# A change to a kernel

A Trainium2 kernel in Tile for eight cores. Each change is traced through the code before it is run; then its result is given, and at the end why.

## The inputs

From the reference program:

~~~python
D_MODEL = 1024
BATCH = 1
SEQ = 2048
DEPTH = 1
LRU_HEADS = 16
LRU_HEAD_DIM = 64
D_LRU = LRU_HEADS * LRU_HEAD_DIM
SC_GROUPS = 8
SC_GROUP_DIM = 64
D_SC = SC_GROUPS * SC_GROUP_DIM
D_MIX = D_LRU + D_SC
D_IN = 2 * D_LRU + 3 * D_SC
LRU_CONV_WIDTH = 4
SC_CONV_WIDTH = 3
RG_C = 8.0
D_FF = 3 * D_MODEL
FFN_CONV_WIDTH = 3
EPS = 1e-6
kernel_name = "hymba_style_rglru_shortconv_convffn"
_drawn_inputs = setup_float32
def setup_float32(seed: int = 0) -> dict:
    key = jax.random.key(0)
    ks = jax.random.split(key, 20)
    f32 = jnp.float32
    res_scale = (2.0 * DEPTH) ** -0.5
    x = jax.random.normal(ks[0], (BATCH, SEQ, D_MODEL), f32)
    norm1_g = 1.0 + 0.02 * jax.random.normal(ks[1], (DEPTH, D_MODEL), f32)
    w_in = jax.random.normal(ks[2], (DEPTH, D_MODEL, D_IN), f32) * D_MODEL ** -0.5
    lru_conv_w = jax.random.normal(ks[3], (DEPTH, LRU_CONV_WIDTH, D_LRU), f32) * LRU_CONV_WIDTH ** -0.5
    lru_conv_b = 0.02 * jax.random.normal(ks[4], (DEPTH, D_LRU), f32)
    lru_wa = jax.random.normal(ks[5], (DEPTH, LRU_HEADS, LRU_HEAD_DIM, LRU_HEAD_DIM), f32) * LRU_HEAD_DIM ** -0.5
    lru_ba = 0.02 * jax.random.normal(ks[6], (DEPTH, D_LRU), f32)
    lru_wx = jax.random.normal(ks[7], (DEPTH, LRU_HEADS, LRU_HEAD_DIM, LRU_HEAD_DIM), f32) * LRU_HEAD_DIM ** -0.5
    lru_bx = 0.02 * jax.random.normal(ks[8], (DEPTH, D_LRU), f32)
    u = jax.random.uniform(ks[9], (DEPTH, D_LRU), f32, minval=0.9, maxval=0.999)
    a0 = u ** (1.0 / RG_C)
    lru_lambda = jnp.log(a0) - jnp.log1p(-a0)
    sc_conv_w = jax.random.normal(ks[10], (DEPTH, SC_CONV_WIDTH, D_SC), f32) * SC_CONV_WIDTH ** -0.5
    w_out = jax.random.normal(ks[11], (DEPTH, D_MIX, D_MODEL), f32) * D_MIX ** -0.5 * res_scale
    norm2_g = 1.0 + 0.02 * jax.random.normal(ks[12], (DEPTH, D_MODEL), f32)
    w_up = jax.random.normal(ks[13], (DEPTH, D_MODEL, 2 * D_FF), f32) * D_MODEL ** -0.5
    ffn_conv_w = jax.random.normal(ks[14], (DEPTH, FFN_CONV_WIDTH, 2 * D_FF), f32) * FFN_CONV_WIDTH ** -0.5
    w_down = jax.random.normal(ks[15], (DEPTH, D_FF, D_MODEL), f32) * D_FF ** -0.5 * res_scale
    final_g = 1.0 + 0.02 * jax.random.normal(ks[16], (D_MODEL,), f32)
    return {"x": x, "norm1_g": norm1_g, "w_in": w_in, "lru_conv_w": lru_conv_w,
            "lru_conv_b": lru_conv_b, "lru_wa": lru_wa, "lru_ba": lru_ba, "lru_wx": lru_wx,
            "lru_bx": lru_bx, "lru_lambda": lru_lambda, "sc_conv_w": sc_conv_w, "w_out": w_out,
            "norm2_g": norm2_g, "w_up": w_up, "ffn_conv_w": ffn_conv_w, "w_down": w_down,
            "final_g": final_g}
def setup_float32(seed=0):
    import zlib
    import numpy as np
    out = dict(_drawn_inputs(seed))
    spreads = {}
    factors = {'norm1_g': 3.493,
     'lru_ba': 55.859,
     'lru_bx': 57.883,
     'norm2_g': 17.363,
     'final_g': 8.176,
     'lru_conv_b': 5.713}
    for name, (base, spread) in spreads.items():
        noise = np.random.default_rng([zlib.crc32(name.encode()), seed]).standard_normal(out[name].shape)
        drawn = base * np.exp(spread * noise) if base else spread * noise
        out[name] = __import__('jax').numpy.asarray(drawn.astype(out[name].dtype))
    for name, factor in factors.items():
        out[name] = (out[name] * factor).astype(out[name].dtype)
    return out
def setup_inputs():
    return {k: jnp.asarray(v).astype(jnp.bfloat16) for k, v in setup_float32(0).items()}
~~~

## The kernel

This version passes the check below.

~~~python
import numpy as np
from contextlib import ExitStack
import concourse.bass as bass
from concourse import mybir
from concourse.masks import make_identity
from concourse.libnrt import PhysicalAddress
from concourse.replica_groups import get_dma_mask_from_physical, logical_to_physical_core_id
BF = mybir.dt.bfloat16
F32 = mybir.dt.float32
ACTF = mybir.ActivationFunctionType
OP = mybir.AluOpType
EPS = 1e-6
NB = 10
NW = 8
GS = 6
WS = 0
def input_shard_spec():
    return {"x": (None, ("core_a", "core_b", "hbm"), None)}
def kernel(tc, ins, outs):
    nc = tc.nc
    out = outs[0]
    x = ins["x"]
    groups = [list(range(8))]
    V, S, G, T = nc.vector, nc.scalar, nc.gpsimd, nc.tensor
    blk_np = np.kron(np.eye(3, dtype=np.float32), np.ones((8, 8), np.float32))
    blk_dram = nc.inline_tensor(blk_np, name="blk_tab")
    with tc.sbuf_pool(name="const", bufs=1) as cp, \
         tc.sbuf_pool(name="ring", bufs=NB) as ring, \
         tc.sbuf_pool(name="act", bufs=1) as ap_, \
         tc.psum_pool(name="ps", bufs=8) as pp:
        def ps(shape, dt=F32):
            return pp.tile(shape, dt, tag="ps", name="ps")
        eng = mybir.EngineType
        ms = ExitStack()
        ms.enter_context(tc.manual_schedule(engines={eng.PE, eng.Activation, eng.DVE, eng.Pool, eng.SP}))
        epst = cp.tile([128, 1], F32, name="epst")
        V.memset(epst[:], EPS)
        S.preload_act_table_set("natural_log_exp_and_others")
        junkw = cp.tile([128, 512], BF, name="junkw")
        V.memset(junkw[:], 0.0)
        ones = cp.tile([128, 128], BF, name="ones")
        V.memset(ones[:], 1.0)
        WG = cp.tile([128, 2, 8, 128], BF, name="WG")
        V.memset(WG[:], 0.0)
        mtab = cp.tile([128, 8], F32, name="mtab")
        V.memset(mtab[:], 1.0)
        V.memset(mtab[:, 0:1], 0.0)
        ss1 = cp.tile([128, 2, 2], F32, name="ss1")
        warm = cp.tile([128, 1], F32, name="warm")
        x0 = cp.tile([128, 1024], BF, name="x0")
        x1t = cp.tile([128, 1024], BF, name="x1t")
        xl = cp.tile([24, 128], BF, name="xl")
        idm = cp.tile([24, 24], BF, name="idm")
        evh = cp.tile([24, 8, 128], BF, name="evh")
        nc.sync.dma_start(out=x0[:], in_=x[0, 0:128, :])
        nc.sync.dma_start(out=xl[:], in_=x[0, 253:256, :].rearrange("t (d q) -> (t d) q", q=128))
        S.dma_start(out=x1t[:], in_=x[0, 128:256, :])
        p_act = nc.scalar.partition_id()
        p_dve = nc.vector.partition_id()
        def rows(a):
            return a.flatten().rearrange("(r q) -> r q", q=128)
        P0 = cp.tile([16, 128], BF, name="P0")
        P1 = cp.tile([56, 128], BF, name="P1")
        P2 = cp.tile([100, 128], BF, name="P2")
        P3 = cp.tile([72, 128], BF, name="P3")
        ident = cp.tile([128, 128], BF, name="ident")
        identf = cp.tile([128, 128], F32, name="identf")
        blk = cp.tile([24, 24], F32, name="blk")
        make_identity(nc, ident[:])
        G.dma_start(out=P0[0:8, :], in_=rows(ins["norm1_g"][:, :]))
        G.dma_start(out=P0[8:16, :], in_=rows(ins["lru_lambda"][:, :]))
        nc.sync.dma_start(out=blk[:], in_=blk_dram[:, :])
        every = ap_.tile([128, 128], F32, name="every")
        stT = ap_.tile([16, 128], F32, name="stT")
        xst = ExitStack()
        xcc = xst.enter_context(tc.collective(replica_groups=groups, shared_outs=[evh[:], every[:]], sems=2))
        inc = xcc.remote_dma_broadcast_einops(evh[:], xl[:], remote_sem=xcc.sems[1], repeat="R p f -> S p R f")
        nc.sync.dma_start(out=P1[0:32, :], in_=rows(ins["lru_conv_w"][0, :, :]))
        nc.sync.dma_start(out=P1[32:40, :], in_=rows(ins["lru_conv_b"][:, :]))
        nc.sync.dma_start(out=P1[40:48, :], in_=rows(ins["lru_ba"][:, :]))
        nc.sync.dma_start(out=P1[48:56, :], in_=rows(ins["lru_bx"][:, :]))
        make_identity(nc, identf[:])
        xcc.wait_inc(xcc.sems[1], inc, acquire=[evh[:]])
        wup_ps = ps([128, 512])
        g1 = cp.tile([128, 16], F32, name="g1")
        tpg = ps([128, 1024], BF)
        for i in range(NW):
            if i == 7:
                T.transpose(out=tpg[:, 0:16], in_=P0[:], identity=ident[0:16, 0:16])
            T.matmul(out=wup_ps[:], lhsT=ones[:], rhs=junkw[:], start=True, stop=True)
        def load_gates():
            for gi, nme in enumerate(["lru_wa", "lru_wx"]):
                wv = ins[nme][0].rearrange("(c t) i j -> t i c j", t=2)
                for t2 in range(2):
                    nc.sync.dma_start(out=WG[64 * t2:64 * t2 + 64, gi, :, 64 * t2:64 * t2 + 64], in_=wv[t2])
        fw = rows(ins["ffn_conv_w"][0, :, :])
        def chunk_in(w, c0, parts=1, between=None):
            t = ring.tile([128, 8, 512], BF, tag="w", name="w")
            src = w[0].rearrange("(k p) n -> p k n", p=128)[:, :, c0:c0 + 512]
            kk = 512 // parts
            for i in range(parts):
                nc.sync.dma_start(out=t[:, :, i * kk:(i + 1) * kk], in_=src[:, :, i * kk:(i + 1) * kk])
                if i == 0 and between:
                    between()
            return t
        def chunk_row(w, r0):
            t = ring.tile([128, 4, 1024], BF, tag="w", name="w")
            src = w[0][r0:r0 + 512, :].rearrange("(k p) n -> p k n", p=128)
            nc.sync.dma_start(out=t[:], in_=src)
            return t
        nc.sync.dma_start(out=P2[0:12, :], in_=rows(ins["sc_conv_w"][0, :, :]))
        win = {}
        for n, c0 in enumerate([0, 2560, 512, 3072, 2048, 1024, 1536]):
            win[c0] = chunk_in(ins["w_in"], c0, parts=2 if n < 3 else 1)
            if n == 0:
                load_gates()
            if n == 2:
                nc.sync.dma_start(out=P2[12:20, :], in_=rows(ins["norm2_g"][:, :]))
                nc.sync.dma_start(out=P2[20:92, :], in_=fw[0:72, :])
                nc.sync.dma_start(out=P3[:], in_=fw[72:144, :])
                nc.sync.dma_start(out=P2[92:100, :], in_=rows(ins["final_g"][:].unsqueeze(0)))
        wout = {c: chunk_row(ins["w_out"], c * 512) for c in (2, 0)}
        wup = {}
        wdn = []
        def load_up():
            wout[1] = chunk_row(ins["w_out"], 512)
            for c in range(6):
                wup[c] = chunk_in(ins["w_up"], c * 512)
                wup[c + 6] = chunk_in(ins["w_up"], 3072 + c * 512)
            wdn.extend(chunk_row(ins["w_down"], c * 512) for c in range(6))
        hT = ap_.tile([128, 8, 259], BF, name="hT")
        with tc.sbuf_pool(name="nrm", bufs=1) as np_:
            junk = np_.tile([128, 1024], BF, name="junk")
            junk2 = np_.tile([128, 1024], BF, name="junk2")
            rs1 = cp.tile([128, 2], F32, name="rs1")
            ssum = cp.tile([128, 2], F32, name="ssum")
            ssh = cp.tile([24, 1], F32, name="ssh")
            rsh = cp.tile([24, 1], F32, name="rsh")
            sp = cp.tile([128, 8], F32, name="sp")
            nat = cp.tile([128, 8], F32, name="nat")
            ch = cp.tile([128, 1, 8], F32, name="ch")
            xns = [np_.tile([128, 1024], BF, name="xn0"), np_.tile([128, 1024], BF, name="xn1")]
            xnh = np_.tile([24, 128], BF, name="xnh")
            def ssq(c):
                xx = (x0, x1t)[c]
                S.activation(out=junk[:, 0:512], in_=xx[:, 0:512], func=ACTF.Square, accum_out=ss1[:, c, 0:1])
                V.scalar_tensor_tensor(out=junk2[:, 0:512], in0=xx[:, 512:1024], scalar=1.0, in1=xx[:, 512:1024],
                                       op0=OP.mult, op1=OP.mult, accum_out=ss1[:, c, 1:2])
            def rsq(o, i, n):
                S.activation(out=o, in_=i, func=ACTF.Ln, scale=1.0 / 1024, bias=epst[0:n, :])
                S.activation(out=o, in_=o, func=ACTF.Exp, scale=-0.5)
            def ln(o, i, n):
                S.activation(out=o, in_=i, func=ACTF.Ln, scale=1.0 / 1024, bias=epst[0:n, :])
            def ex(o):
                S.activation(out=o, in_=o, func=ACTF.Exp, scale=-0.5)
            shp = ps([128, 512])
            ssq(0)
            V.tensor_add(ssum[:, 0:1], ss1[:, 0, 0:1], ss1[:, 0, 1:2])
            ssq(1)
            V.tensor_add(ssum[:, 1:2], ss1[:, 1, 0:1], ss1[:, 1, 1:2])
            V.tensor_copy(g1[:], tpg[:, 0:16])
            V.tensor_scalar(out=idm[:], in0=ident[0:24, 0:24], scalar1=mtab[0:24, bass.ds(p_dve, 1)], scalar2=None, op0=OP.mult)
            for i in range(2):
                T.matmul(out=wup_ps[:], lhsT=ones[:], rhs=junkw[:], start=True, stop=True)
            ln(rs1[:, 0:1], ssum[:, 0:1], 128)
            ex(rs1[:, 0:1])
            ln(rs1[:, 1:2], ssum[:, 1:2], 128)
            ex(rs1[:, 1:2])
            V.tensor_scalar(out=xns[0][:], in0=x0[:], scalar1=rs1[:, 0:1], scalar2=None, op0=OP.mult)
            V.tensor_scalar(out=xns[1][:], in0=x1t[:], scalar1=rs1[:, 1:2], scalar2=None, op0=OP.mult)
            slot = evh[:, bass.ds((p_act + 7) % 8, 1), :].rearrange("p r q -> p (r q)")
            S.activation(out=nat[:], in_=g1[:, 8:16], func=ACTF.Abs)
            S.activation(out=junk[0:24, 0:128], in_=slot, func=ACTF.Square, accum_out=ssh[:])
            S.activation(out=nat[:], in_=nat[:], func=ACTF.Exp, scale=-1.0)
            tps = [ps([128, 2, 512], BF) for _ in range(5)]
            where = [(0, 0), (0, 1), (1, 0), (1, 1), (2, 0), (2, 1), (3, 0), (4, 0)]
            for c in range(2):
                for d in range(8):
                    b, e = where[d]
                    T.transpose(out=tps[b][:, e, c * 128:c * 128 + 128], in_=xns[c][:, d * 128:(d + 1) * 128],
                                identity=ident[:])
                if c == 0:
                    T.matmul(out=shp[0:24, 0:1], lhsT=blk[:], rhs=ssh[:], start=True, stop=True)
            ln(rsh[:], shp[0:24, 0:1], 24)
            S.activation(out=nat[:], in_=nat[:], func=ACTF.Ln, bias=1.0)
            ex(rsh[:])
            S.activation(out=xnh[:], in_=slot, func=ACTF.Copy, scale=rsh[:])
            T.matmul(out=shp[:, 64:88], lhsT=xnh[:], rhs=idm[:], start=True, stop=True)
            for d in range(8):
                b, e = where[d]
                if d in (4, 5, 7):
                    S.activation(out=hT[:, d, 3:259], in_=tps[b][:, e, 0:256], func=ACTF.Copy, scale=g1[:, d:d + 1])
                else:
                    V.tensor_scalar(out=hT[:, d, 3:259], in0=tps[b][:, e, 0:256], scalar1=g1[:, d:d + 1], scalar2=None,
                                    op0=OP.mult)
                if d == 7:
                    S.activation(out=sp[:], in_=g1[:, 8:16], func=ACTF.Relu, scale=-1.0)
                if d == 1:
                    V.tensor_tensor(out=hT[:, :, 0:3], in0=shp[:, 64:88].rearrange("p (t d) -> p d t", d=8),
                                    in1=g1[:, 0:8].unsqueeze(2).to_broadcast([128, 8, 3]), op=OP.mult)
        V.tensor_tensor(out=sp[:], in0=sp[:], in1=nat[:], op=OP.add)
        V.tensor_scalar(out=ch[:, 0, :], in0=sp[:], scalar1=-4.0, scalar2=None, op0=OP.mult)
        par = cp.tile([128, 56], F32, name="par")
        tp = ps([128, 1024], BF)
        T.transpose(out=tp[:, 0:56], in_=P1[:], identity=ident[0:56, 0:56])
        V.tensor_copy(par[:], tp[:, 0:56])
        def lw(i, ct): return par[:, i * 8 + ct:i * 8 + ct + 1]
        def lb(ct): return par[:, 32 + ct:33 + ct]
        par2 = cp.tile([128, 172], F32, name="par2")
        def sw(i, ct): return par2[:, i * 4 + ct:1 + i * 4 + ct]
        def g2(d): return par2[:, 12 + d:13 + d]
        def FWQ(i, ft):
            q = 20 + i * 48 + ft
            return q + 8 if q >= 92 else q
        def fwc(i, ft):
            q = FWQ(i, ft)
            return par2[:, q:q + 1]
        hb = cp.tile([128, 16], F32, name="hb")
        V.tensor_scalar(out=hb[:], in0=par[:, 40:56], scalar1=0.5, scalar2=None, op0=OP.mult)
        def zmm(col, q0):
            w = win[(col // 512) * 512]
            cc = col % 512
            pt = ps([128, 512])
            n = 259 - q0
            for i, k in enumerate((0, 1, 4, 2, 3, 5, 6, 7)):
                T.matmul(out=pt[:, 0:n], lhsT=w[:, k, cc:cc + 128], rhs=hT[:, k, q0:259], start=(i == 0), stop=(i == 7))
            return pt
        y = ap_.tile([128, 12, 256], BF, name="y")
        xb1 = ap_.tile([128, 8, 256], BF, name="xb1")
        with tc.sbuf_pool(name="lru", bufs=1, reuse_waits="tile") as lp, \
                tc.sbuf_pool(name="lru2", bufs=3, reuse_waits="tile") as lp2:
            xc = lp.tile([128, 8, 256], BF, name="xc")
            av = lp.tile([128, 8, 256], F32, name="av")
            th = lp.tile([128, 8, 256], F32, name="th")
            bv = lp.tile([128, 8, 256], BF, name="bv")
            gel = lp.tile([128, 8, 256], BF, name="gel")
            sr = lp.tile([128, 8], F32, name="sr")
            st = lp.tile([128, 16], F32, name="st")
            trh = lp.tile([128, 8, 256], F32, name="trh")
            csb = lp.tile([128, 4, 258], BF, name="csb")
            tt_ = lp.tile([128, 4, 258], BF, name="tt_")
            bsb = lp.tile([128, 4, 256], BF, name="bsb")
            zp, rp, ip, tr, ti, la = {}, {}, {}, {}, {}, {}
            pq = []
            def pool_fill(n):
                for _ in range(min(n, len(pq))):
                    pq.pop(0)()
            def conv(ct, fill=()):
                fill = list(fill) + [lambda: None] * 2
                t0 = lp2.tile([128, 256], F32, name="t0")
                z = zp.pop(ct)
                S.activation(out=t0[:], in_=z[:, 3:259], func=ACTF.Identity, scale=lw(3, ct), bias=lb(ct))
                t1 = lp2.tile([128, 256], F32, name="t1")
                V.scalar_tensor_tensor(out=t1[:], in0=z[:, 2:258], scalar=lw(2, ct), in1=t0[:], op0=OP.mult, op1=OP.add)
                fill[0]()
                t2 = lp2.tile([128, 256], F32, name="t2")
                V.scalar_tensor_tensor(out=t2[:], in0=z[:, 1:257], scalar=lw(1, ct), in1=t1[:], op0=OP.mult, op1=OP.add)
                fill[1]()
                V.scalar_tensor_tensor(out=xc[:, ct, :], in0=z[:, 0:256], scalar=lw(0, ct), in1=t2[:], op0=OP.mult, op1=OP.add)
            def gates(ct):
                rp[ct] = ps([128, 512])
                T.matmul(out=rp[ct][:, 0:256], lhsT=WG[:, 0, ct, :], rhs=xc[:, ct, :], start=True, stop=True)
                ip[ct] = ps([128, 512])
                T.matmul(out=ip[ct][:, 0:256], lhsT=WG[:, 1, ct, :], rhs=xc[:, ct, :], start=True, stop=True)
                S.activation(out=trh[:, ct, :], in_=rp.pop(ct)[:, 0:256], func=ACTF.Tanh, scale=0.5, bias=hb[:, ct:ct + 1],
                             accum_out=sr[:, ct:ct + 1])
                ti[ct] = lp2.tile([128, 256], BF, name="ti")
                S.activation(out=ti[ct][:], in_=ip.pop(ct)[:, 0:256], func=ACTF.Tanh, scale=0.5, bias=hb[:, 8 + ct:9 + ct])
                la[ct] = lp2.tile([128, 256], F32, name="la")
                G.tensor_scalar(out=la[ct][:], in0=trh[:, ct, :], scalar1=1.0, scalar2=ch[:, 0, ct:ct + 1], op0=OP.add, op1=OP.mult)
                pool_fill(2)
            def decay(ct):
                S.activation(out=av[:, ct, :], in_=la[ct][:], func=ACTF.Exp)
                S.activation(out=th[:, ct, :], in_=la.pop(ct)[:], func=ACTF.Tanh, scale=-0.5)
            def drive_a(ct):
                V.scalar_tensor_tensor(out=bv[:, ct, :], in0=ti.pop(ct)[:], scalar=1.0, in1=xc[:, ct, :], op0=OP.add, op1=OP.mult)
            def drive_b(ct):
                V.scalar_tensor_tensor(out=bv[:, ct, :], in0=av[:, ct, :], scalar=1.0, in1=bv[:, ct, :], op0=OP.add, op1=OP.mult)
            cps, xps, bps, c0s = {}, {}, {}, {}
            def sc_mm(ct, which):
                if which == 0:
                    cps[ct] = zmm(2560 + ct * 128, 1)
                elif which == 1:
                    xps[ct] = zmm(3072 + ct * 128, 1)
                else:
                    bps[ct] = zmm(2048 + ct * 128, 3)
            def sc_c(ct):
                S.activation(out=csb[:, ct, :], in_=cps.pop(ct)[:, 0:258], func=ACTF.Copy)
            def sc_x(ct):
                V.tensor_tensor(out=tt_[:, ct, :], in0=xps.pop(ct)[:, 0:258], in1=csb[:, ct, :], op=OP.mult)
            def sc_conv(ct):
                c0 = lp.tile([128, 256], F32, name=f"c0_{ct}")
                c1 = lp2.tile([128, 256], F32, name="c1")
                c0s[ct] = c0
                pq.extend([
                    lambda: G.tensor_scalar(out=c0[:], in0=tt_[:, ct, 0:256], scalar1=sw(0, ct), scalar2=0.0, op0=OP.mult, op1=OP.add),
                    lambda: G.tensor_scalar(out=c1[:], in0=tt_[:, ct, 1:257], scalar1=sw(1, ct), scalar2=0.0, op0=OP.mult, op1=OP.add),
                    lambda: G.tensor_add(c0[:], c0[:], c1[:]),
                    lambda: G.tensor_scalar(out=c1[:], in0=tt_[:, ct, 2:258], scalar1=sw(2, ct), scalar2=0.0, op0=OP.mult, op1=OP.add),
                    lambda: G.tensor_add(c0[:], c0[:], c1[:]),
                ])
            def sc_y(ct):
                G.tensor_tensor(out=y[:, 8 + ct, :], in0=bsb[:, ct, :], in1=c0s.pop(ct)[:], op=OP.mult)
            def sc_b(ct):
                S.activation(out=bsb[:, ct, :], in_=bps.pop(ct)[:, 0:256], func=ACTF.Copy)
            def zl(i):
                zp[i] = zmm(i * 128, 0)
            def lag(i):
                return [lambda: drive_a(i), lambda: drive_b(i)] if i >= 0 else ()
            zl(0)
            zl(1)
            conv(0)
            S.preload_act_table_set("exp_and_others")
            zl(2)
            conv(1)
            zl(3)
            conv(2)
            gates(0)
            decay(0)
            sc_mm(0, 0)
            conv(3, lag(0))
            gates(1)
            sc_c(0)
            decay(1)
            sc_mm(1, 0)
            sc_mm(2, 0)
            zl(4)
            conv(4, lag(1))
            gates(2)
            sc_c(1)
            decay(2)
            sc_mm(3, 0)
            zl(5)
            conv(5, lag(2))
            gates(3)
            sc_c(2)
            decay(3)
            tpp = ps([128, 1024], BF)
            T.transpose(out=tpp[:, 0:100], in_=P2[:], identity=ident[0:100, 0:100])
            T.transpose(out=tpp[:, 100:172], in_=P3[:], identity=ident[0:72, 0:72])
            V.tensor_copy(par2[:], tpp[:, 0:172])
            zl(6)
            conv(6, lag(3))
            gates(4)
            sc_c(3)
            decay(4)
            zl(7)
            sc_mm(0, 1)
            sc_x(0)
            sc_conv(0)
            conv(7, lag(4))
            gates(5)
            decay(5)
            sc_mm(1, 1)
            sc_x(1)
            sc_conv(1)
            gates(6)
            decay(6)
            sc_mm(2, 1)
            sc_mm(3, 1)
            gates(7)
            decay(7)
            drive_a(5)
            s1 = lp.tile([128, 8], F32, name="s1")
            drive_a(6)
            drive_b(5)
            drive_a(7)
            V.scalar_tensor_tensor(out=s1[:], in0=sr[:], scalar=256.0, in1=ch[:, 0, :], op0=OP.add, op1=OP.mult)
            drive_b(6)
            drive_b(7)
            for ct in (2, 3):
                sc_x(ct)
                sc_conv(ct)
            S.activation(out=st[:, 0:8], in_=s1[:], func=ACTF.Exp)
            thb = lp.tile([128, 8, 256], BF, name="thb")
            for c0, c1 in ((0, 2), (2, 5), (5, 8)):
                S.activation(out=thb[:, c0:c1, :], in_=th[:, c0:c1, :], func=ACTF.Sqrt, scale=0.25)
            S.activation(out=warm[:], in_=th[:, 7, 0:1], func=ACTF.Gelu_apprx_tanh)
            for ct in range(4):
                sc_mm(ct, 2)
                sc_b(ct)
            pool_fill(99)
            for ct in range(4):
                sc_y(ct)
            def drive_c(ct):
                V.tensor_tensor(out=bv[:, ct, :], in0=bv[:, ct, :], in1=thb[:, ct, :], op=OP.mult)
            def scan1(ct):
                V.tensor_tensor_scan(out=trh[:, ct, 0:256], data0=av[:, ct, 0:256], data1=bv[:, ct, 0:256], initial=0.0,
                                     op0=OP.mult, op1=OP.add)
            drive_c(0)
            for ct in range(8):
                if ct < 7:
                    drive_c(ct + 1)
                scan1(ct)
            V.tensor_copy(st[:, 8:16].unsqueeze(2), trh[:, :, 255:256])
            def gate(ct):
                gp = zmm(1024 + ct * 128, 3)
                S.activation(out=gel[:, ct, :], in_=gp[:, 0:256], func=ACTF.Gelu_apprx_tanh)
            for ct in range(GS):
                gate(ct)
            def xtr(c):
                xx = (x0, x1t)[c]
                xp = ps([128, 8, 128], BF)
                for d in range(8):
                    T.transpose(out=xp[:, d, :], in_=xx[:, d * 128:(d + 1) * 128], identity=ident[:])
                return xp
            xp0 = xtr(0)
            stp = ps([128, 512])
            T.transpose(out=stp[0:16, 0:128], in_=st[:], identity=identf[:])
            V.tensor_copy(stT[:], stp[0:16, 0:128])
            recv = xcc.sems[0]
            inc = xcc.remote_dma_broadcast_einops(every[:].rearrange_multi_partition("(r p) f -> r p f", r=8), stT[:],
                                                  remote_sem=recv, repeat="R p f -> S R p f")
            xcc.wait_inc(recv, inc, acquire=[every[:]])
            xst.close()
            gatet = lp.tile([16, 1], F32, name="gatet")
            nc.sync.dma_start(out=gatet[:], in_=every[112:128, 0:1])
            load_up()
            xT = lp.tile([128, 8, 256], BF, name="xT")
            for ct in range(GS, 8):
                gate(ct)
            S.activation(out=xT[:, :, 0:128], in_=xp0[:], func=ACTF.Copy)
            xp1 = xtr(1)
            V.tensor_copy(xT[:, :, 128:256], xp1[:])
            wps = [ps([128, 512]) for _ in range(7)]
            def wsc(ks, ds_):
                for k in ks:
                    for d in ds_:
                        T.matmul(out=wps[d][:, 0:256], lhsT=wout[2][:, k, d * 128:(d + 1) * 128], rhs=y[:, 8 + k, :],
                                 start=(k == 0), stop=False)
            wsc(range(WS), range(7))
            evp = ps([128, 512])
            T.transpose(out=evp[:, 0:128], in_=every[:], identity=identf[:])
            AA = lp.tile([128, 8, 9], F32, name="AA")
            HH = lp.tile([128, 8, 9], F32, name="HH")
            V.memset(AA[:], 0.0)
            V.memset(HH[:], 0.0)
            ev = evp[:, 0:128].rearrange("p (r s c) -> p s c r", r=8, s=2)
            V.tensor_copy(AA[:, :, 1:9], ev[:, 0])
            V.tensor_copy(HH[:, :, 1:9], ev[:, 1])
            CC = lp.tile([128, 72], F32, name="CC")
            V.tensor_tensor_scan(out=CC[:], data0=AA[:].rearrange("p a b -> p (a b)"),
                                 data1=HH[:].rearrange("p a b -> p (a b)"), initial=0.0, op0=OP.mult, op1=OP.add)
            car = lp.tile([128, 8], F32, name="car")
            V.tensor_copy(car[:].unsqueeze(2), CC[:].rearrange("p (a b) -> p a b", b=9)[:, :, bass.ds(p_dve, 1)])
            wsc(range(WS, 4), range(7))
            wps.append(ps([128, 512]))
            wsc(range(4), [7])
            for ct in range(8):
                hs = lp2.tile([128, 256], BF, name="hs")
                V.tensor_tensor_scan(out=hs[:], data0=av[:, ct, :], data1=bv[:, ct, :], initial=car[:, ct:ct + 1],
                                     op0=OP.mult, op1=OP.add)
                V.tensor_tensor(out=y[:, ct, :], in0=hs[:], in1=gel[:, ct, :], op=OP.mult)
            for k in range(6):
                for d in range(8):
                    T.matmul(out=wps[d][:, 0:256], lhsT=wout[k // 4][:, k % 4, d * 128:(d + 1) * 128], rhs=y[:, k, :],
                             start=False, stop=False)
            for d in range(8):
                for k in (6, 7):
                    T.matmul(out=wps[d][:, 0:256], lhsT=wout[1][:, k % 4, d * 128:(d + 1) * 128], rhs=y[:, k, :],
                             start=False, stop=(k == 7))
            x1g = ap_.tile([128, 8, 256], BF, name="x1g")
            sq = ap_.tile([128, 8, 256], BF, name="sq")
            S.activation(out=warm[:], in_=epst[:], func=ACTF.Abs_reciprocal_sqrt)
            for d in range(8):
                V.tensor_tensor(out=xb1[:, d, :], in0=wps[d][:, 0:256], in1=xT[:, d, :], op=OP.add)
                S.activation(out=x1g[:, d, :], in_=xb1[:, d, :], func=ACTF.Copy, scale=g2(d))
                if d % 2 == 0:
                    G.tensor_tensor(out=sq[:, d, :], in0=xb1[:, d, :], in1=xb1[:, d, :], op=OP.mult)
                else:
                    V.tensor_tensor(out=sq[:, d, :], in0=xb1[:, d, :], in1=xb1[:, d, :], op=OP.mult)
        ms.close()
        ssp = ps([128, 512])
        for d in range(8):
            T.matmul(out=ssp[:, 0:256], lhsT=ones[:], rhs=sq[:, d, :], start=(d == 0), stop=(d == 7))
        rs2 = ap_.tile([128, 256], F32, name="rs2")
        S.activation(out=rs2[:], in_=ssp[:, 0:256], func=ACTF.Abs_reciprocal_sqrt, scale=1.0 / 1024, bias=epst[:])
        h2 = ap_.tile([128, 8, 256], BF, name="h2")
        for d in range(8):
            V.tensor_tensor(out=h2[:, d, :], in0=x1g[:, d, :], in1=rs2[:], op=OP.mult)
        with tc.sbuf_pool(name="ffn", bufs=3, reuse_waits="tile") as fp, tc.sbuf_pool(name="fin", bufs=1, reuse_waits="tile") as fin:
            gT = fin.tile([128, 24, 256], BF, name="gT")
            ub = fin.tile([128, 2, 48, 2], F32, name="ub")
            ubr = fin.tile([128, 8, 96], F32, name="ubr")
            fw3 = fin.tile([128, 3, 48], F32, name="fw3")
            for i in range(3):
                for h in range(2):
                    G.tensor_copy(fw3[:, i, 24 * h:24 * h + 24], par2[:, FWQ(i, 24 * h):FWQ(i, 24 * h) + 24])
            def upmm(col, src):
                w = wup[col // 512]
                cc_ = col % 512
                pt = ps([128, 512])
                for k in range(8):
                    T.matmul(out=pt[:, 0:256], lhsT=w[:, k, cc_:cc_ + 128], rhs=src[:, k, :], start=(k == 0), stop=(k == 7))
                return pt
            for f in range(24):
                raw = f < 2
                us = [upmm(hf * 3072 + f * 128, x1g if raw else h2) for hf in range(2)]
                if raw:
                    for hf in range(2):
                        sc_ = fp.tile([128, 512], F32, name="us")
                        V.tensor_tensor(out=sc_[:, 0:256], in0=us[hf][:, 0:256], in1=rs2[:], op=OP.mult)
                        us[hf] = sc_
                a0, a1, res = [], [], []
                for hf in range(2):
                    a0.append(fp.tile([128, 256], F32, name=f"a0_{hf}"))
                    S.activation(out=a0[hf][:, 2:256], in_=us[hf][:, 2:256], func=ACTF.Copy, scale=fwc(2, hf * 24 + f))
                    if raw:
                        S.activation(out=ub[:, 0, hf * 24 + f, :], in_=us[hf][:, 0:2], func=ACTF.Copy)
                        S.activation(out=ub[:, 1, hf * 24 + f, :], in_=us[hf][:, 254:256], func=ACTF.Copy)
                    else:
                        S.activation(out=ub[:, :, hf * 24 + f, :],
                                     in_=us[hf][:, 0:508].rearrange("p (a b) -> p a b", b=254)[:, :, 0:2], func=ACTF.Copy)
                for hf in range(2):
                    a1.append(fp.tile([128, 256], F32, name=f"a1_{hf}"))
                    V.scalar_tensor_tensor(out=a1[hf][:, 2:256], in0=us[hf][:, 1:255], scalar=fwc(1, hf * 24 + f),
                                           in1=a0[hf][:, 2:256], op0=OP.mult, op1=OP.add)
                for hf in range(2):
                    res.append(fp.tile([128, 256], BF, name=f"a2_{hf}"))
                    V.scalar_tensor_tensor(out=res[hf][:, 2:256], in0=us[hf][:, 0:254], scalar=fwc(0, hf * 24 + f),
                                           in1=a1[hf][:, 2:256], op0=OP.mult, op1=OP.add)
                gg = fp.tile([128, 256], BF, name="gg")
                S.activation(out=gg[:, 2:256], in_=res[0][:, 2:256], func=ACTF.Gelu_apprx_tanh)
                G.tensor_tensor(out=gT[:, f, 2:256], in0=gg[:, 2:256], in1=res[1][:, 2:256], op=OP.mult)
            dfg = fin.tile([128, 8, 128], BF, name="dfg")
            for d in range(8):
                G.tensor_scalar(out=dfg[:, d, :], in0=ident[:], scalar1=par2[:, 92 + d:93 + d], scalar2=0.0,
                                op0=OP.mult, op1=OP.add)
            p_sp = nc.sync.partition_id()
            pieces = [(128, 128, 4), (0, 80, 5), (80, 48, 6)]
            points = {(0, 1): {21: 1}, (1, 0): {7: 2}, (1, 1): {12: 1}, (2, 0): {6: 2}}
            NP = len(pieces)
            evs = []
            for p, (_, n, _) in enumerate(pieces):
                if p < 2:
                    evs.append([ring.tile([128, 4, 1024], BF, tag="w", name="w") for _ in range(2)])
                else:
                    evs.append([fin.tile([n, 3, 1024], BF, name=f"evn{p}"), fin.tile([n, 4, 1024], BF, name=f"evf{p}")])
            ev_aps = [e[:] for pair in evs for e in pair]
            ms.enter_context(tc.manual_schedule(engines={eng.PE, eng.Activation, eng.DVE, eng.Pool, eng.SP}))
            with tc.collective(replica_groups=groups, shared_outs=ev_aps + [ubr[:]], sems=2 * NP + 1) as cc:
                pend = []
                def flush(k=None):
                    for _ in range(len(pend) if k is None else min(k, len(pend))):
                        pend.pop(0)()
                def down(acc, f, ds_, d0, t0, n, start, stop):
                    for j, d in enumerate(ds_):
                        T.matmul(out=acc[:, (d - d0) * n:(d - d0 + 1) * n],
                                 lhsT=wdn[f // 4][:, f % 4, d * 128:(d + 1) * 128], rhs=gT[:, f, t0:t0 + n],
                                 start=start and j == 0, stop=stop and j == len(ds_) - 1)
                def finish_group(p, acc, d0, d1, st_):
                    t0, n, _ = pieces[p]
                    g = d1 - d0
                    x2, sq3, fps, ssq = st_
                    V.tensor_tensor(out=x2[:, d0:d1, :], in0=acc[:, 0:g * n].rearrange("p (a b) -> p a b", b=n),
                                    in1=xb1[:, d0:d1, t0:t0 + n], op=OP.add)
                    S.activation(out=sq3[:, d0:d1, :], in_=x2[:, d0:d1, :], func=ACTF.Square)
                    def mm():
                        for d in range(d0, d1):
                            T.matmul(out=fps[d // 4][0:n, (d % 4) * 128:(d % 4 + 1) * 128], lhsT=x2[:, d, :], rhs=dfg[:, d, :],
                                     start=True, stop=True)
                        for d in range(d0, d1):
                            T.matmul(out=ssq[0:n, 0:1], lhsT=sq3[:, d, :], rhs=ones[:, 0:1], start=(d == 0), stop=(d == 7))
                    pend.append(mm)
                def finish_piece(p, st_):
                    t0, n, _ = pieces[p]
                    x2, sq3, fps, ssq = st_
                    def fin_():
                        rs = fin.tile([n, 1], F32, name=f"rs3_{p}")
                        S.activation(out=rs[:], in_=ssq[0:n, 0:1], func=ACTF.Abs_reciprocal_sqrt, scale=1.0 / 1024,
                                     bias=epst[0:n, :])
                        fo = fin.tile([n, 1024], BF, name=f"fo{p}")
                        S.activation(out=fo[:, 0:512], in_=fps[0][0:n, :], func=ACTF.Copy, scale=rs[:])
                        V.tensor_scalar(out=fo[:, 512:1024], in0=fps[1][0:n, :], scalar1=rs[:], scalar2=None, op0=OP.mult)
                        send(p, fo)
                    pend.append(fin_)
                def send(p, fo):
                    t0, n, _ = pieces[p]
                    ev = [evs[p][0][0:n, 0:3, :], evs[p][1][0:n, 0:4, :]]
                    dst = out[0].rearrange("(r t) f -> t r f", r=8)[t0:t0 + n]
                    for arm in tc.SwitchCoreId([eng.Pool], n=128):
                        r = arm.logical % 8
                        tgt = logical_to_physical_core_id(arm.logical - r, arm.node_id_4)
                        pa = PhysicalAddress.from_phys(tgt)
                        if r == 0:
                            for h, qs in enumerate((range(1, 4), range(4, 8))):
                                total = 0
                                for q in qs:
                                    src = logical_to_physical_core_id(arm.logical + q, arm.node_id_4)
                                    total += get_dma_mask_from_physical(src, tgt).bit_count()
                                cc.wait_inc(cc.sems[2 * p + h], total, acquire=[ev[h]])
                        else:
                            cc.remote_dma(ev[r // 4][:, (r - 1) % 4 if r < 4 else r - 4, :], fo[:], remote_sem=cc.sems[2 * p + r // 4], pid=pa.pnc,
                                          routing_id=pa.rid, dma_engine_mask=get_dma_mask_from_physical(arm.pa.phys, tgt))
                    nc.sync.dma_start(out=dst[:, 0, :], in_=fo[:], cond=(p_sp == 0))
                    nc.sync.dma_start(out=dst[:, 1:4, :], in_=ev[0], cond=(p_sp == 0))
                    nc.sync.dma_start(out=dst[:, 4:8, :], in_=ev[1], cond=(p_sp == 0))
                cc.wait_entry_barrier(synchronizes=ev_aps + [ubr[:]])
                inc = cc.remote_dma_broadcast_einops(ubr[:], ub[:, 1].rearrange("p a b -> p (a b)"), remote_sem=cc.sems[2 * NP],
                                                     repeat="R p f -> S p R f")
                cc.wait_inc(cc.sems[2 * NP], inc, acquire=[ubr[:]])
                ext = fin.tile([128, 48, 4], F32, name="ext")
                rx = fin.tile([128, 48, 2], F32, name="rx")
                rt = fin.tile([128, 48, 2], F32, name="rt")
                gx = fin.tile([128, 24, 2], F32, name="gx")
                def w3(i):
                    return fw3[:, i, :].unsqueeze(2).to_broadcast([128, 48, 2])
                V.tensor_copy(ext[:, :, 2:4], ub[:, 0])
                V.tensor_tensor(out=rx[:], in0=ext[:, :, 2:4], in1=w3(2), op=OP.mult)
                V.tensor_scalar(out=ext[:, :, 0:2], in0=ubr[:, bass.ds((p_dve + 7) % 8, 1), :].rearrange("p r (a b) -> p (r a) b", b=2),
                                scalar1=mtab[:, bass.ds(p_dve, 1)], scalar2=None, op0=OP.mult)
                for i in (1, 0):
                    V.tensor_tensor(out=rt[:], in0=ext[:, :, i:i + 2], in1=w3(i), op=OP.mult)
                    V.tensor_tensor(out=rx[:], in0=rx[:], in1=rt[:], op=OP.add)
                S.activation(out=gx[:], in_=rx[:, 0:24, :], func=ACTF.Gelu_apprx_tanh)
                V.tensor_tensor(out=gT[:, :, 0:2], in0=gx[:], in1=rx[:, 24:48, :], op=OP.mult)
                S.activation(out=warm[:], in_=epst[:], func=ACTF.Abs_reciprocal_sqrt)
                for p, (t0, n, da) in enumerate(pieces):
                    accs = [ps([128, 512]) for _ in range(2)]
                    st_ = (fin.tile([128, 8, n], BF, name=f"x2_{p}"), fin.tile([128, 8, n], BF, name=f"sq3_{p}"),
                           [ps([128, 512]) for _ in range(2)], ps([128, 512]))
                    grp = [(0, da), (da, 8)]
                    split = 14 if p == 0 else 0
                    for f in range(split):
                        for a in range(2):
                            down(accs[a], f, range(*grp[a]), grp[a][0], t0, n, f == 0, False)
                    for a in range(2):
                        for f in range(split, 24):
                            down(accs[a], f, range(*grp[a]), grp[a][0], t0, n, f == 0, f == 23)
                            flush(points.get((p, a), {}).get(f, 0))
                        finish_group(p, accs[a], *grp[a], st_)
                    finish_piece(p, st_)
                flush()
            ms.close()
~~~

## The check

Each version is built for the chip and then run in the instruction-level simulator with its race detector on. The run must end, and the outputs must be finite and agree with the reference within bounds. A version can fail by a data race, a semaphore race, a deadlock, NaN or inf, wrong values, a read of memory that it has not written, or a refusal by the build. The simulator fills memory that was never written with NaN and refuses most reads of bytes that still belong to an earlier tile. Tile gives a tile its slot at its first write; tiles of one tag take their slots in the order in which the code first writes them, while other ready work may be reordered; a deadlock over slots is found when the kernel is built. The race detector takes semaphore waits and drains, with what follows from them, as order. Queue order serves between TensorE's matmuls and transposes, except in the row-tile case below; on another engine it does not order a compute instruction's write after an earlier compute instruction's read, whatever the distance. It also counts as data races, when nothing orders them, two engines on one PSUM bank and 32-partition quadrant, reads included; two matmuls from different row tiles of one tiling mode into one bank and quadrant; and two Pool instructions in which different Q7 cores both read or both write the same 16 partitions, the cores being counted from each operand's start partition. A wait on an engine's compute instruction covers its earlier compute instructions. Most reads of SBUF or PSUM bytes last written under another tensor's name are refused, padding included.

## Change 1, to the kernel above

~~~diff
--- before.py
+++ after.py
@@ -184,9 +184,7 @@
             ln(rsh[:], shp[0:24, 0:1], 24)
             S.activation(out=nat[:], in_=nat[:], func=ACTF.Ln, bias=1.0)
             ex(rsh[:])
-            S.activation(out=xnh[:], in_=slot, func=ACTF.Copy, scale=rsh[:])
-            T.matmul(out=shp[:, 64:88], lhsT=xnh[:], rhs=idm[:], start=True, stop=True)
-            for d in range(8):
+            for d in (0, 1, 2, 4, 3, 5, 6, 7):
                 b, e = where[d]
                 if d in (4, 5, 7):
                     S.activation(out=hT[:, d, 3:259], in_=tps[b][:, e, 0:256], func=ACTF.Copy, scale=g1[:, d:d + 1])
@@ -195,9 +193,8 @@
                                     op0=OP.mult)
                 if d == 7:
                     S.activation(out=sp[:], in_=g1[:, 8:16], func=ACTF.Relu, scale=-1.0)
-                if d == 1:
-                    V.tensor_tensor(out=hT[:, :, 0:3], in0=shp[:, 64:88].rearrange("p (t d) -> p d t", d=8),
-                                    in1=g1[:, 0:8].unsqueeze(2).to_broadcast([128, 8, 3]), op=OP.mult)
+                if d == 4:
+                    S.activation(out=xnh[:], in_=slot, func=ACTF.Copy, scale=rsh[:])
         V.tensor_tensor(out=sp[:], in0=sp[:], in1=nat[:], op=OP.add)
         V.tensor_scalar(out=ch[:, 0, :], in0=sp[:], scalar1=-4.0, scalar2=None, op0=OP.mult)
         par = cp.tile([128, 56], F32, name="par")
@@ -217,11 +214,22 @@
             return par2[:, q:q + 1]
         hb = cp.tile([128, 16], F32, name="hb")
         V.tensor_scalar(out=hb[:], in0=par[:, 40:56], scalar1=0.5, scalar2=None, op0=OP.mult)
-        def zmm(col, q0):
+        def zmm(col, q0, split=False):
             w = win[(col // 512) * 512]
             cc = col % 512
             pt = ps([128, 512])
             n = 259 - q0
+            if split:
+                ks = (0, 1, 4, 2, 3, 5, 6, 7)
+                for i, k in enumerate(ks):
+                    T.matmul(out=pt[:, 3:259], lhsT=w[:, k, cc:cc + 128], rhs=hT[:, k, 3:259], start=(i == 0), stop=(i == 7))
+                    if i == 4:
+                        T.matmul(out=shp[:, 64:88], lhsT=xnh[:], rhs=idm[:], start=True, stop=True)
+                        V.tensor_tensor(out=hT[:, :, 0:3], in0=shp[:, 64:88].rearrange("p (t d) -> p d t", d=8),
+                                        in1=g1[:, 0:8].unsqueeze(2).to_broadcast([128, 8, 3]), op=OP.mult)
+                for i, k in enumerate(ks):
+                    T.matmul(out=pt[:, 0:3], lhsT=w[:, k, cc:cc + 128], rhs=hT[:, k, 0:3], start=(i == 0), stop=(i == 7))
+                return pt
             for i, k in enumerate((0, 1, 4, 2, 3, 5, 6, 7)):
                 T.matmul(out=pt[:, 0:n], lhsT=w[:, k, cc:cc + 128], rhs=hT[:, k, q0:259], start=(i == 0), stop=(i == 7))
             return pt
@@ -304,7 +312,7 @@
             def sc_b(ct):
                 S.activation(out=bsb[:, ct, :], in_=bps.pop(ct)[:, 0:256], func=ACTF.Copy)
             def zl(i):
-                zp[i] = zmm(i * 128, 0)
+                zp[i] = zmm(i * 128, 0, split=(i == 0))
             def lag(i):
                 return [lambda: drive_a(i), lambda: drive_b(i)] if i >= 0 else ()
             zl(0)
~~~

### Trace

1. The diff, hunk by hunk.
 - Hunk 1 removes the ScalarE write of `xnh` and the TensorE write of `shp[:, 64:88]` ahead of the `hT` loop, and changes that loop's order to 0,1,2,4,3,5,6,7.
 - Hunk 2 removes the `d == 1` VectorE write of `hT[:, :, 0:3]` and puts the `xnh` write after `d == 4`.
 - Hunk 3 gives `zmm` a `split` form: eight matmuls into `pt[:, 3:259]`, with the `shp` matmul and the `hT[:, :, 0:3]` write after the fifth, then eight matmuls into `pt[:, 0:3]`.
 - Hunk 4 has `zl(0)` call that form. Tags, semaphores and tile shapes are unchanged.

2. Hunk 1, loop order. `where` gives d=4 `(2, 0)`, d=3 `(1, 1)`, d=5 `(2, 1)`. Each trip reads its own 256 columns of a `tps` tile and writes its own `hT[:, d, 3:259]`. Could ScalarE (d=4) and VectorE meet in one PSUM bank? d=4 and d=5 share `tps[2]` and both go to ScalarE; d=0..3 and d=6 go to VectorE on `tps[0]`, `tps[1]`, `tps[3]`; d=7 is alone on `tps[4]`. No bank has two readers' engines, and all 8 values of d occur once.

3. Hunk 2, `xnh`. `S.activation(out=xnh[:], in_=slot, func=ACTF.Copy, scale=rsh[:])` needs `rsh` and `evh`. `ex(rsh[:])` precedes the loop on ScalarE, and `xcc.wait_inc(xcc.sems[1], inc, acquire=[evh[:]])` stands far above. The first reader of `xnh` is now the matmul in `zmm`, later in the code than this write. `idm` is written by VectorE before the transposes. Both matmul operands have 24 partitions from 0 and the output is 128 by 24: legal.

4. Who still reads `shp` between the two writes? `ln(rsh[:], shp[0:24, 0:1], 24)` reads column 0 on ScalarE. The new matmul into columns 64:88 has `start=True`; by the Trainium skill's PSUM page that clears bits, not data, over the bank. The ScalarE read reaches `xnh` through `rsh`, so the matmul, which needs `xnh`, is ordered after it. No collision.

5. Slots of tag `ps`, eight buffers. First writes in code order: `wup_ps`, `tpg`, `tps[0]`..`tps[4]`, `shp`, which fills 8. `tp` then needs a slot: `wup_ps` ended with the warm-up matmuls. `pt` of `zl(0)` needs another: `tpg` ended with `V.tensor_copy(g1[:], tpg[:, 0:16])`. Does `shp`, now living longer, starve `pt`? No; `pt` takes a slot whose reader ran long before. `zl(1)` can take that of `tps[0]`, read by d=0 and 1, both before the new code. After the `hT[:, :, 0:3]` write `shp` is free too.

6. Is there a cycle between PE and DVE? PE order: transpose of `P1`, main matmuls k=0,1,4,2,3, the `shp` matmul, then k=5,6,7, then the eight small ones. VectorE order: `hT` for d=0,1,2,3,6, then `sp`, `ch`, the `par` copy, `hb`, then the `hT[:, :, 0:3]` write. The `par` copy waits for the transpose, first in PE's list. The `hT[:, :, 0:3]` write waits for the `shp` matmul, which needs only `xnh`, `idm` and earlier PE work. The small matmuls wait for the VectorE write. Even if overlap were judged coarsely and k=5 waited for VectorE, VectorE waits for nothing after k=4. The order closes.

7. Written bits in `pt`. Trip i=0 with `start=True` writes columns 3..258; i=1..7 add; the group ends at i=7. The `shp` matmul between i=4 and i=5 starts in `shp`'s bank, so it clears nothing in `pt`. Then i=0 of the second loop starts on columns 0..2 and clears the whole bank's bits, but the main group has no matmul left, and its data stay. Trips i=1..7 hit only columns 0..2, whose bits are set. Columns 0..258 hold complete sums, so `conv(0)` reads `z[:, 0:256]` through `z[:, 3:259]` fully written.

8. Could ScalarE read `z[:, 3:259]` in `conv(0)` while the small matmuls still write columns 0..2 of that bank? Addresses are disjoint, but same-bank accesses of two engines within a tensor are serialized by Tile, so the ScalarE read waits for the last small matmul.

9. `hT[:, :, 0:3]`. Matmuls in flight read columns 3..258, disjoint elements. The first readers are the small matmuls, then `zl(1)` over `hT[:, k, 0:259]`, both after the write in code. The operands are one PSUM input, one SBUF input `g1` and an SBUF output: legal for VectorE. Every column of `hT` has a writer.

10. Lifetime of `xnh`: `np_` closes after the `hT` loop, yet the matmul that reads `xnh` now stands inside `zl(0)`, with pools `lru` and `lru2` open over possibly the same bytes. Is anything written there before the read? `tp`, `par`, `hb`, `y` and `xb1` are not in those pools. A tile gets its slot at its first write, and the first in these pools is `t0` of `conv(0)`, after `zl(0)` and `zl(1)`.

11. Can `t0` land early and spoil `xnh`? `t0` is written by the ScalarE instruction that reads `z` of `zl(0)`. By step 8 that waits for the last small matmul, which follows the `xnh` matmul on PE; the Trainium skill's TensorE page says matmuls start and complete in program order. `t1`, `t2` and `xc` follow from `t0`; `csb`, `trh` and the rest come later still. So the bytes read are those written under the name `xnh`. A tile's release depends on all its accessors, and the late matmul is one, with no dependence on a `lru` tile; no cycle arises. Whether the builder objects to the late use is not printed.

12. Weighing. Accumulation, bank use, slots and PE/DVE order all close. The riskiest new access is the read of `xnh` after its pool's block; it is closed by `S.activation(out=t0[:], in_=z[:, 3:259], ...)`, the first write into the successor pools, which cannot start before that read. The remaining doubt is a refusal by the build of that late use. The forecast is a pass, with moderate confidence.

Verdict before the run: it passes the check (chance of passing: 62 in 100).

### Result

The version passed the check.

## Why change 1 passed

A near version read memory that it had not written, or went out of bounds:

~~~text
concourse.bass_interp.WorkerFailure: Worker process crashed during simulation: 1 (exit code 1), 2 (exit code 1), 3 (exit code 1), 4 (exit code 1), 5 (exit code 1), 6 (exit code 1), 7 (exit code 1), 8 (exit code 1)
Worker 1 raised RuntimeError: Attempt to read data for psum tensor ps_221 (id: 3) accessed memory that's uninitialized
(The other workers' errors are in this exception's `raised`, and on stderr.)
~~~

From that version to this one:

~~~diff
--- before.py
+++ after.py
@@ -196,7 +196,4 @@
                 if d == 4:
                     S.activation(out=xnh[:], in_=slot, func=ACTF.Copy, scale=rsh[:])
-                if d == 3:
-                    V.tensor_tensor(out=hT[:, :, 0:3], in0=shp[:, 64:88].rearrange("p (t d) -> p d t", d=8),
-                                    in1=g1[:, 0:8].unsqueeze(2).to_broadcast([128, 8, 3]), op=OP.mult)
         V.tensor_tensor(out=sp[:], in0=sp[:], in1=nat[:], op=OP.add)
         V.tensor_scalar(out=ch[:, 0, :], in0=sp[:], scalar1=-4.0, scalar2=None, op0=OP.mult)
@@ -227,5 +224,8 @@
                 for i, k in enumerate(ks):
                     T.matmul(out=pt[:, 3:259], lhsT=w[:, k, cc:cc + 128], rhs=hT[:, k, 3:259], start=(i == 0), stop=(i == 7))
-                T.matmul(out=shp[:, 64:88], lhsT=xnh[:], rhs=idm[:], start=True, stop=True)
+                    if i == 4:
+                        T.matmul(out=shp[:, 64:88], lhsT=xnh[:], rhs=idm[:], start=True, stop=True)
+                        V.tensor_tensor(out=hT[:, :, 0:3], in0=shp[:, 64:88].rearrange("p (t d) -> p d t", d=8),
+                                        in1=g1[:, 0:8].unsqueeze(2).to_broadcast([128, 8, 3]), op=OP.mult)
                 for i, k in enumerate(ks):
                     T.matmul(out=pt[:, 0:3], lhsT=w[:, k, cc:cc + 128], rhs=hT[:, k, 0:3], start=(i == 0), stop=(i == 7))
@@ -313,5 +313,5 @@
                 S.activation(out=bsb[:, ct, :], in_=bps.pop(ct)[:, 0:256], func=ACTF.Copy)
             def zl(i):
-                zp[i] = zmm(i * 128, 0)
+                zp[i] = zmm(i * 128, 0, split=(i == 0))
             def lag(i):
                 return [lambda: drive_a(i), lambda: drive_b(i)] if i >= 0 else ()
~~~

The change could most easily have broken at the three halo columns: `hT[:, :, 0:3]` has to be written from `shp[:, 64:88]`, and those columns have to be written first. In the version that passed, `T.matmul(out=shp[:, 64:88], lhsT=xnh[:], rhs=idm[:], start=True, stop=True)` stands directly before the VectorE read, both under `if i == 4:`, and the `pt[:, 0:3]` matmuls follow. `zl` calls `split=(i == 0)`, so this runs once, before any other `zmm` reads `hT[:, k, 0:259]`.

In the near version the VectorE read stood in the `hT` loop under `if d == 3:`, while the `shp` matmul stood in the `split` branch of `zmm`, and `zl` called `zmm(i * 128, 0)` without `split`. The lines shown issue no write of columns 64:88 at all; even with the call, the write would come later in the code than the read. The message, a read of uninitialized `psum tensor ps_221`, fits `shp`. The message gives no line, but by the code columns 64:88 of `shp` are the only PSUM columns there that are read and never written: `zl(0)` fills columns 0 to 258 of its `pt`, and every other PSUM read is the same as in the version that passed. The rule is the check's own: a VectorE read like this one needs an earlier write of those bytes, under the tensor's own name.

The second `start=True`, on `pt[:, 0:3]`, clears bits and not data (the PSUM skill page), so the finished columns 3 to 258 stay.

On a chip. No chip run of this version is shown, and a pass in the simulator leaves that open.

The trace in hindsight. The forecast was right. Step 9 decided it: the halo's writer precedes the small matmuls and `zl(1)`; step 7 closed the written bits.

Step 5's count holds: `wup_ps`, `tpg`, five `tps` and `shp` are 8, and `shp` is last, since its first write, the `blk` matmul at c == 0, follows the first transpose into each `tps` tile. One clause of step 6 is false as worded, "VectorE waits for nothing after k=4": the `hT[:, :, 0:3]` write waits for the `shp` matmul, which follows trip i == 4, that is k=3. It waits for nothing from k=5 on, so the step's conclusion stands. 

The doubt left open at the end of step 11, the use of `xnh` after `np_` closes, is settled by the run: no refusal by the build and no stale read. Step 8 rested on Tile's same-bank tracking, which the run does not contradict.

To carry over. When a change moves a small matmul and the read of its PSUM columns into a helper's optional branch, check that some call takes the branch, and that the write stands before the read in code order.
